# Phase A of the gated-delta mixer: projection order, key-normalisation pipeline, buffer counts and deferred SiLU depth reworked

A Trainium2 kernel in Tile, reviewed for correctness before it was run.

## The reference

~~~python
import math
import jax, jax.numpy as jnp
from jax import lax
import numpy as np
D_MODEL = 1024
BATCH = 1
SEQ = 1024
DEPTH = 2
DEC_BATCH = 8
DEC_SEQ = 8
PAST_LEN = 8192
PAGE_SIZE = 128
N_MIXERS = 2
N_A = (DEPTH + N_MIXERS - 1) // N_MIXERS
N_B = DEPTH // N_MIXERS
N_META = 16
EPS = 1e-6
GDN_HEADS = 8
GDN_DK = 128
GDN_DV = 128
GDN_KEY = GDN_HEADS * GDN_DK
GDN_VAL = GDN_HEADS * GDN_DV
GDN_CONV_CH = 2 * GDN_KEY + GDN_VAL
GDN_PROJ = GDN_CONV_CH + GDN_VAL + 2 * GDN_HEADS
GDN_CONV_W = 4
GDN_CHUNK = 64
POOL_WINDOWS = (2, 4, 8, 16)
POOL_GROUPS = 4
POOL_GW = D_MODEL // POOL_GROUPS
POOL_BUF = max(POOL_WINDOWS) - 1
D_FF = 2816
FFN_CONV_W = 3
kernel_name = 'gdn_pool_convffn_hybrid_step'
def rmsnorm(x, w):
    xf = x.astype(jnp.float32)
    y = xf * lax.rsqrt(jnp.mean(xf * xf, axis=-1, keepdims=True) + EPS)
    return (y * w.astype(jnp.float32)).astype(x.dtype)
def l2norm(x):
    return x * lax.rsqrt(jnp.sum(x * x, axis=-1, keepdims=True) + EPS)
def causal_dwconv(prev, x, w):
    width = w.shape[0]
    L = x.shape[1]
    xcat = jnp.concatenate([prev.astype(x.dtype), x], axis=1)
    out = w[0].astype(x.dtype) * xcat[:, :L]
    for j in range(1, width):
        out = out + w[j].astype(x.dtype) * xcat[:, j:j + L]
    return out, xcat[:, L:]
def _to_blocks(t, pad, chunk):
    t = jnp.pad(t, [(0, 0), (pad, 0)] + [(0, 0)] * (t.ndim - 2))
    t = t.reshape((t.shape[0], t.shape[1] // chunk, chunk) + t.shape[2:])
    return jnp.moveaxis(t, 3, 1)
def gated_delta_rule(q, k, v, g, beta, S0, chunk):
    B, L, H, _ = q.shape
    DV = v.shape[-1]
    pad = (-L) % chunk
    q, k, v, g, beta = [_to_blocks(t.astype(jnp.float32), pad, chunk) for t in (q, k, v, g, beta)]
    G = jnp.cumsum(g, axis=-1)
    idx = jnp.arange(chunk)
    causal = idx[:, None] >= idx[None, :]
    strict = idx[:, None] > idx[None, :]
    decay = jnp.exp(jnp.where(causal, G[..., :, None] - G[..., None, :], -jnp.inf))
    kk = jnp.einsum('bhnid,bhnjd->bhnij', k, k)
    lower = jnp.where(strict, beta[..., :, None] * kk * decay, 0.0)
    eye = jnp.eye(chunk, dtype=jnp.float32)
    T = lax.linalg.triangular_solve(lower + eye, jnp.broadcast_to(eye, lower.shape),
                                    left_side=True, lower=True, unit_diagonal=True)
    U = jnp.einsum('bhnij,bhnje->bhnie', T, v * beta[..., None])
    W = jnp.einsum('bhnij,bhnjd->bhnid', T, k * (beta * jnp.exp(G))[..., None])
    A = jnp.einsum('bhnid,bhnjd->bhnij', q, k) * decay
    q_dec = q * jnp.exp(G)[..., None]
    k_dec = k * jnp.exp(G[..., -1:] - G)[..., None]
    g_tot = jnp.exp(G[..., -1])
    blocks = tuple(jnp.moveaxis(t, 2, 0) for t in (U, W, A, q_dec, k_dec, g_tot))
    def step(S, blk):
        U_c, W_c, A_c, qd_c, kd_c, gt_c = blk
        v_new = U_c - jnp.einsum('bhid,bhde->bhie', W_c, S)
        o = jnp.einsum('bhid,bhde->bhie', qd_c, S) + jnp.einsum('bhij,bhje->bhie', A_c, v_new)
        S = S * gt_c[..., None, None] + jnp.einsum('bhid,bhie->bhde', kd_c, v_new)
        return S, o
    S, o = lax.scan(step, S0.astype(jnp.float32), blocks)
    o = jnp.transpose(o, (1, 0, 3, 2, 4)).reshape(B, -1, H, DV)[:, pad:]
    return o, S
def gdn_mixer(h, conv_prev, S0, w_in, conv_w, A_log, dt_bias, norm_w, w_out, chunk):
    B, L, _ = h.shape
    proj = jnp.einsum('bld,de->ble', h, w_in)
    qkv = proj[..., :GDN_CONV_CH]
    z = proj[..., GDN_CONV_CH:GDN_CONV_CH + GDN_VAL]
    b_logit = proj[..., GDN_CONV_CH + GDN_VAL:GDN_CONV_CH + GDN_VAL + GDN_HEADS]
    a_logit = proj[..., GDN_CONV_CH + GDN_VAL + GDN_HEADS:]
    qkv_c, conv_new = causal_dwconv(conv_prev, qkv, conv_w)
    qkv_c = jax.nn.silu(qkv_c.astype(jnp.float32))
    q = qkv_c[..., :GDN_KEY].reshape(B, L, GDN_HEADS, GDN_DK)
    k = qkv_c[..., GDN_KEY:2 * GDN_KEY].reshape(B, L, GDN_HEADS, GDN_DK)
    v = qkv_c[..., 2 * GDN_KEY:].reshape(B, L, GDN_HEADS, GDN_DV)
    q = l2norm(q) * (GDN_DK ** -0.5)
    k = l2norm(k)
    beta = jax.nn.sigmoid(b_logit.astype(jnp.float32))
    g = -jnp.exp(A_log.astype(jnp.float32)) * jax.nn.softplus(
        a_logit.astype(jnp.float32) + dt_bias.astype(jnp.float32))
    o, S = gated_delta_rule(q, k, v, g, beta, S0, chunk)
    o = o * lax.rsqrt(jnp.mean(o * o, axis=-1, keepdims=True) + EPS) * norm_w.astype(jnp.float32)
    o = o * jax.nn.silu(z.astype(jnp.float32)).reshape(B, L, GDN_HEADS, GDN_DV)
    out = jnp.einsum('ble,ed->bld', o.reshape(B, L, GDN_VAL).astype(h.dtype), w_out)
    return out, conv_new, S
def pool_mixer(h, prev, start_pos, w_grp, scale):
    B, L, _ = h.shape
    hcat = jnp.concatenate([prev.astype(h.dtype), h], axis=1)
    csum = jnp.cumsum(hcat.astype(jnp.float32), axis=1)
    csum = jnp.concatenate([jnp.zeros((B, 1, D_MODEL), jnp.float32), csum], axis=1)
    off = POOL_BUF + 1
    pos = start_pos + jnp.arange(L)
    hf = h.astype(jnp.float32)
    outs = []
    for gi, win in enumerate(POOL_WINDOWS):
        lo, hi = gi * POOL_GW, (gi + 1) * POOL_GW
        wsum = csum[:, off:off + L, lo:hi] - csum[:, off - win:off - win + L, lo:hi]
        cnt = jnp.minimum(win, pos + 1).astype(jnp.float32)[None, :, None]
        pooled = wsum / cnt - hf[..., lo:hi]
        outs.append(jnp.einsum('blc,ce->ble', pooled, w_grp[gi].astype(jnp.float32)))
    out = jnp.concatenate(outs, axis=-1) * scale.astype(jnp.float32)
    return out.astype(h.dtype), hcat[:, L:]
def conv_ffn(h, prev, w_up, conv_w, conv_b, w_down):
    u = jnp.einsum('bld,df->blf', h, w_up)
    uc, buf = causal_dwconv(prev, u, conv_w)
    uc = uc + conv_b.astype(uc.dtype)
    a, b = uc[..., :D_FF], uc[..., D_FF:]
    return jnp.einsum('blf,fd->bld', jax.nn.silu(a) * b, w_down), buf
def trunk(x, gdn_conv_prev, gdn_S0, pool_prev, ffn_prev, start_pos, chunk,
          norm_mix, norm_ffn, gdn_w_in, gdn_conv_w, gdn_A_log, gdn_dt_bias, gdn_norm_w, gdn_w_out,
          pool_w, pool_scale, ffn_w_up, ffn_conv_w, ffn_conv_b, ffn_w_down, norm_final):
    conv_new, S_new, pool_new, ffn_new = [], [], [], []
    for i in range(DEPTH):
        j = i // N_MIXERS
        h = rmsnorm(x, norm_mix[i])
        if i % N_MIXERS == 0:
            m, c, S = gdn_mixer(h, gdn_conv_prev[j], gdn_S0[j], gdn_w_in[j], gdn_conv_w[j],
                                gdn_A_log[j], gdn_dt_bias[j], gdn_norm_w[j], gdn_w_out[j], chunk)
            conv_new.append(c)
            S_new.append(S)
        else:
            m, pbuf = pool_mixer(h, pool_prev[j], start_pos, pool_w[j], pool_scale[j])
            pool_new.append(pbuf)
        x = x + m.astype(x.dtype)
        h = rmsnorm(x, norm_ffn[i])
        f, fbuf = conv_ffn(h, ffn_prev[i], ffn_w_up[i], ffn_conv_w[i], ffn_conv_b[i], ffn_w_down[i])
        ffn_new.append(fbuf)
        x = x + f.astype(x.dtype)
    y = rmsnorm(x, norm_final)
    return y, jnp.stack(conv_new), jnp.stack(S_new), jnp.stack(pool_new), jnp.stack(ffn_new)
def setup_inputs(seed: int = 0) -> dict:
    key = jax.random.key(seed)
    ks = jax.random.split(key, 22)
    def nrm(k, shape, s):
        return jax.random.normal(k, shape, jnp.float32) * s
    dt = jnp.exp(jax.random.uniform(ks[12], (N_A, GDN_HEADS), jnp.float32,
                                    minval=math.log(1e-3), maxval=math.log(1e-1)))
    return {
        'x_prompt': nrm(ks[0], (BATCH, SEQ, D_MODEL), 1.0),
        'x_sample': nrm(ks[1], (DEC_BATCH, DEC_SEQ, D_MODEL), 1.0),
        'state_gdn_conv': nrm(ks[2], (N_A, DEC_BATCH, GDN_CONV_W - 1, GDN_CONV_CH), 1.0),
        'state_gdn_rec': nrm(ks[3], (N_A, DEC_BATCH, GDN_HEADS, GDN_DK, GDN_DV), GDN_DK ** -0.5),
        'state_pool': nrm(ks[4], (N_B, DEC_BATCH, POOL_BUF, D_MODEL), 1.0),
        'state_ffn_conv': nrm(ks[5], (DEPTH, DEC_BATCH, FFN_CONV_W - 1, 2 * D_FF), 1.0),
        'meta_tokens': nrm(ks[6], (N_META, D_MODEL), 1.0),
        'norm_mix': 1.0 + nrm(ks[7], (DEPTH, D_MODEL), 0.02),
        'norm_ffn': 1.0 + nrm(ks[8], (DEPTH, D_MODEL), 0.02),
        'gdn_w_in': nrm(ks[9], (N_A, D_MODEL, GDN_PROJ), D_MODEL ** -0.5),
        'gdn_conv_w': nrm(ks[10], (N_A, GDN_CONV_W, GDN_CONV_CH), GDN_CONV_W ** -0.5),
        'gdn_A_log': jnp.log(jax.random.uniform(ks[11], (N_A, GDN_HEADS), jnp.float32, minval=1.0, maxval=16.0)),
        'gdn_dt_bias': dt + jnp.log(-jnp.expm1(-dt)),
        'gdn_norm_w': 1.0 + nrm(ks[13], (N_A, GDN_DV), 0.02),
        'gdn_w_out': nrm(ks[14], (N_A, GDN_VAL, D_MODEL), GDN_VAL ** -0.5),
        'pool_w': nrm(ks[15], (N_B, POOL_GROUPS, POOL_GW, POOL_GW), POOL_GW ** -0.5),
        'pool_scale': 1.0 + nrm(ks[16], (N_B, D_MODEL), 0.05),
        'ffn_w_up': nrm(ks[17], (DEPTH, D_MODEL, 2 * D_FF), D_MODEL ** -0.5),
        'ffn_conv_w': nrm(ks[18], (DEPTH, FFN_CONV_W, 2 * D_FF), FFN_CONV_W ** -0.5),
        'ffn_conv_b': nrm(ks[19], (DEPTH, 2 * D_FF), 0.01),
        'ffn_w_down': nrm(ks[20], (DEPTH, D_FF, D_MODEL), D_FF ** -0.5),
        'norm_final': 1.0 + nrm(ks[21], (D_MODEL,), 0.02),
    }
def reference(x_prompt, x_sample, state_gdn_conv, state_gdn_rec, state_pool, state_ffn_conv,
              meta_tokens, norm_mix, norm_ffn, gdn_w_in, gdn_conv_w, gdn_A_log, gdn_dt_bias,
              gdn_norm_w, gdn_w_out, pool_w, pool_scale, ffn_w_up, ffn_conv_w, ffn_conv_b,
              ffn_w_down, norm_final):
    Bp = x_prompt.shape[0]
    dtp = x_prompt.dtype
    meta = jnp.broadcast_to(meta_tokens.astype(dtp)[None], (Bp, N_META, D_MODEL))
    xp = jnp.concatenate([meta, x_prompt], axis=1)
    zc = jnp.zeros((N_A, Bp, GDN_CONV_W - 1, GDN_CONV_CH), dtp)
    zS = jnp.zeros((N_A, Bp, GDN_HEADS, GDN_DK, GDN_DV), jnp.float32)
    zp = jnp.zeros((N_B, Bp, POOL_BUF, D_MODEL), dtp)
    zf = jnp.zeros((DEPTH, Bp, FFN_CONV_W - 1, 2 * D_FF), dtp)
    yp, p_conv, p_rec, p_pool, p_ffn = trunk(
        xp, zc, zS, zp, zf, 0, GDN_CHUNK,
        norm_mix, norm_ffn, gdn_w_in, gdn_conv_w, gdn_A_log, gdn_dt_bias, gdn_norm_w, gdn_w_out,
        pool_w, pool_scale, ffn_w_up, ffn_conv_w, ffn_conv_b, ffn_w_down, norm_final)
    y_sample, s_conv, s_rec, s_pool, s_ffn = trunk(
        x_sample, state_gdn_conv, state_gdn_rec, state_pool, state_ffn_conv, PAST_LEN,
        min(GDN_CHUNK, x_sample.shape[1]),
        norm_mix, norm_ffn, gdn_w_in, gdn_conv_w, gdn_A_log, gdn_dt_bias, gdn_norm_w, gdn_w_out,
        pool_w, pool_scale, ffn_w_up, ffn_conv_w, ffn_conv_b, ffn_w_down, norm_final)
    y_prompt = yp[:, N_META:]
    return (y_prompt, y_sample, p_conv, p_rec, p_pool, p_ffn, s_conv, s_rec, s_pool, s_ffn)
_drawn_inputs = setup_inputs
def setup_inputs(seed=0):
    import zlib
    import numpy as np
    out = dict(_drawn_inputs(seed))
    spreads = {}
    factors = {'gdn_norm_w': 12.524,
     'ffn_conv_b': 6.699,
     'norm_final': 20.646,
     'norm_ffn': 2.773,
     'pool_scale': 11.184}
    for name, (base, spread) in spreads.items():
        noise = np.random.default_rng([zlib.crc32(name.encode()), seed]).standard_normal(out[name].shape)
        drawn = base * np.exp(spread * noise) if base else spread * noise
        out[name] = __import__('jax').numpy.asarray(drawn.astype(out[name].dtype))
    for name, factor in factors.items():
        out[name] = (out[name] * factor).astype(out[name].dtype)
    return out
~~~

## The kernel before

This version passed the check below.

Parts that the change does not touch are left out, as marked.

~~~python
import heapq
import itertools
from contextlib import ExitStack
import numpy as np
import concourse.bass as bass
import concourse.tile as tile
from concourse import mybir
F32 = mybir.dt.float32
F32R = mybir.dt.float32r
AF = mybir.ActivationFunctionType
ALU = mybir.AluOpType
PSUM = bass.MemoryType.PSUM
DRAM = bass.MemoryType.DRAM
P = 128
D = 1024
KT = 8
N_META = 16
SEQ = 1024
NPR = N_META + SEQ
NSEQ = 8
LS = 8
NSA = NSEQ * LS
NT = NPR + NSA
CH = 368
NCH = 3
PC2 = NPR - 2 * CH
NTP = 1152
NU = 9
H = 8
FF = 2816
NPAIR = 22
NUP = 44
EPS = 1e-6
NEG = -1e30
GROUPS = ((0, 3), (3, 3), (6, 3))
NEWTON = ((0, 3), (3, 3), (6, 2))
GW = 384
TAIL0 = 1024
INV = 2.8
NTAIL = N_META + NSA
C_NM0, C_NF0, C_NM1, C_NF1, C_NFIN, C_PSC = 0, 8, 16, 24, 32, 40
C_GCW = 48
C_GNW = 144
C_FCW = 145
C_FCB = C_FCW + 2 * NUP * 3
C_ALOG = C_FCB + 2 * NUP
C_DTB = C_ALOG + 1
NCV = C_DTB + 1
K_ONE, K_PR = 0, 128
NCK = 128 + 64
K_ID, K_MF, K_MT, K_RB = 0, 128, 256, 384
NCM = 384 + 9
class Slots:
# ... lines 54 to 57 left out
    def tick(self):
        self.t += 1
        while self.q and self.q[0][0] <= self.t:
            heapq.heappop(self.q)[2]()
    def drain(self):
        while self.q:
            self.t = max(self.t, self.q[0][0])
            heapq.heappop(self.q)[2]()
    def spawn(self, gen, prev=None):
        job = Job(gen, prev)
        def step(at):
            if not job.done:
                d = job.step()
                if d is not None:
                    self.n += 1
                    heapq.heappush(self.q, (at + d, self.n, lambda: step(at + d)))
        step(self.t)
        return job
class Job:
    def __init__(self, gen, prev=None):
        self.gen, self.done, self.prev = gen, False, prev
    def step(self):
        if self.prev and not self.prev.done:
            return 1
        d = next(self.gen, None)
        self.done = d is None
        return d
    def finish(self):
        if self.prev:
            self.prev.finish()
        while not self.done:
            self.step()
class Stream:
# ... lines 91 to 95 left out
    def need(self, i):
        while self.ns <= i:
            if self.nf == self.ns:
                self._fetch()
            self._prep()
    def prep(self, most=2):
        while most and self.ns < min(self.nf, self.low + self.bufs) \
                and self.slots.t - self.st[self.ns][1] >= self.delay:
            self._prep()
            most -= 1
# ... lines 106 to 110 left out
    def fetch(self, n=0):
        while self.nf < len(self.seq):
            if isinstance(self.seq[self.nf], tuple):
                if self.nf > self.ns or self.nf >= self.low + self.bufs:
                    break
            elif self.nf >= self.ns + (n or self.stages):
                break
            self._fetch()
    def _tiles(self):
        return [self.pool.tile([P, 512], F32R, tag=self.tag + t, name=nm, bufs=self.bufs)
                for t, nm in (("h", "whi"), ("l", "wlo"))]
    def _prep(self):
        st = self.st.pop(self.ns)[0]
        hi, lo = self._tiles()
        self.nc.scalar.copy(hi, st)
        self.nc.gpsimd.tensor_tensor(lo, st, hi.bitcast(F32), op=ALU.subtract)
        self.parts[self.ns] = (hi, lo)
        self.ns += 1
    def _fetch(self):
# ... lines 130 to 137 left out
        st = self.spare.pop() if self.spare else \
            self.pool.tile([P, 512], F32, tag=self.tag + "s", name="wst", bufs=self.stages)
# ... lines 140 to 142 left out
def weave(main, total, fillers, idle):
    fl = [[g, c, a, b, 0.0, e] for g, c, a, b, e in fillers]
    done = 0.0
    def deficit(f, x):
        return f[1] * min(1.0, (x - f[2]) / (f[3] - f[2])) - f[4]
    for cost in main:
        done += cost
        x = done / total
        blocked = []
        while True:
            live = [f for f in fl if f[0] is not None and f not in blocked and x > f[2] and deficit(f, x) > 0]
            if not live:
                break
            f = max(live, key=lambda f: deficit(f, x) / f[1])
            c = next(f[0], None)
            if c is None:
                f[0] = None
            elif not c:
                blocked.append(f)
            else:
                f[4] += c
    for f in fl:
        if f[5]:
            for _ in f[0] or ():
                idle()
def build(nc, tc, I, O, stop=None):
    es = ExitStack()
    V, A, G, T, SY = nc.vector, nc.scalar, nc.gpsimd, nc.tensor, nc.sync
    slots = Slots()
    def pool(name, bufs=1, ctx=es, space=None, side=None):
# ... lines 173 to 177 left out
        return ctx.enter_context(tc.tile_pool(name=name, bufs=bufs, **kw))
    per = pool("per")
    dr = pool("dr", space=DRAM)
    cv = per.tile([P, NCV], F32, name="cv")
    ck = per.tile([P, NCK], F32, name="ck")
    epsc = per.tile([P, 1], F32, name="epsc")
    V.memset(epsc, EPS)
    epsq = per.tile([P, 1], F32, name="epsq")
    V.memset(epsq, EPS * P * EPS)
    onec = per.tile([P, 1], F32, name="onec")
# ... lines 188 to 190 left out
    cm = mixp.tile([P, NCM], F32, name="cm")
    ident = cm[:, K_ID:K_ID + P]
    ones = ck[:, K_ONE:K_ONE + P]
    hhi = hlo = None
    over = 0
    def new_h(ctx, ov):
        nonlocal hhi, hlo, over
        hp = pool("hp", 1, ctx)
        over = ov
        hhi = hp.tile([P, KT, NT + (NCH - 1) * ov], F32R, name="hhi")
        hlo = hp.tile([P, KT, NT + (NCH - 1) * ov], F32R, name="hlo")
    def col(c):
        return cv[:, c:c + 1]
    def ck_(c):
        return slice(c * CH, (c + 1) * CH)
    def v3(a, t=P):
        return a.rearrange("p (u t) -> p u t", t=t)
    def flat(a):
        return a.rearrange("p u t -> p (u t)")
    table = [None]
    def lnexp():
        if table[0] != "ln":
            A.preload_act_table_set("natural_log_exp_and_others")
# ... lines 214 to 217 left out
    def mm3(ps, hi, lo, kts, rhi, rlo, start=True, stop=True, tick=2):
        n = len(kts)
        for j, (w, k) in enumerate(kts):
            ws = slice(w * P, (w + 1) * P)
            T.matmul(ps, hi[:, ws], rhi(k), start=start and j == 0, stop=False)
            T.matmul(ps, hi[:, ws], rlo(k), start=False, stop=False)
            T.matmul(ps, lo[:, ws], rhi(k), start=False, stop=stop and j == n - 1)
            if tick and (j + 1) % tick == 0:
                slots.tick()
    def hcol(c, a, b):
        t0 = c * (CH + over)
        return slice(t0 + a, t0 + b)
    def hview(c, a=0):
        s = hcol(c, a, CH)
        return (lambda k: hhi[:, k, s]), (lambda k: hlo[:, k, s])
    KALL = [(k, k) for k in range(KT)]
    def rstd_steps(xc, tp, psp, tag, out, pace=1):
        acc = tp.tile([P, 2, CH], F32, tag="nac", name="nac")
        sqs = []
        for i in range(4):
            sq = tp.tile([P, 2, CH], F32, tag="nsq", name="nsq")
# ... lines 239 to 241 left out
            if i:
                V.tensor_tensor(acc, sqs[0] if i == 1 else acc, sq, op=ALU.add)
        yield 2 * pace
        ss = psp.tile([P, 512], F32, tag=tag, name="ss")
# ... lines 246 to 248 left out
        r = tp.tile([P, CH], F32, tag="nr", name="nr")
        lnexp()
        A.activation(r, ss[:, :CH], AF.Ln, bias=epsc, scale=1.0 / D)
        A.activation(r, r, AF.Exp, scale=-0.5)
        out.append(r)
        yield pace
    def norm_steps(xc, wcol, c, tp, psp, tag, pace=1, pace2=1):
        out = []
        yield from rstd_steps(xc, tp, psp, tag, out, pace)
        yield from scale_steps(xc, wcol, c, tp, out[0], pace=pace2)
    def scale_steps(xc, wcol, c, tp, r, even=V, odd=G, pace=1):
        s = hcol(c, 0, CH)
        if c and over:
            for h in (hhi, hlo):
                A.copy(h[:, :, hcol(c, -over, 0)], h[:, :, hcol(c - 1, CH - over, CH)])
        late = None
        for k in range(KT):
            hf = tp.tile([P, CH], F32, tag="nhf", name="nhf")
# ... lines 267 to 270 left out
            def late(k=k, hf=hf):
                (odd if k % 2 else even).tensor_tensor(hlo[:, k, s], hf, hhi[:, k, s].bitcast(F32),
                                                       op=ALU.subtract)
            yield pace
        late()
        yield pace
    kd_d = [dr.tile([P, NTP], F32, name=f"kd{h}") for h in range(H)]
    qd_d = [dr.tile([P, NTP], F32, name=f"qd{h}") for h in range(H)]
    vd_d = [dr.tile([P, NTP], F32, name=f"vd{h}") for h in range(H)]
    zd_d = [dr.tile([P, NTP], F32, name=f"zd{h}") for h in range(H)]
    Qd_d = dr.tile([H, P, NTP], F32, name="Qd")
    Ed_d = [dr.tile([P, NTP], F32, name=f"Ed{h}") for h in range(H)]
    qb_d = dr.tile([P, 64, 64], F32, name="qb")
    xb_d = dr.tile([P, 4096], F32, name="xb")
    xt_d = dr.tile([P, 4096], F32, name="xt")
    x8_d = dr.tile([H, NTAIL, NTAIL], F32, name="x8")
    grow_d = dr.tile([H, NTP], F32, name="grow")
    brow_d = dr.tile([H, NTP], F32, name="brow")
    cols = mixp.tile([P, NU, 3, H], F32, name="cols")
    ea = ExitStack()
    new_h(ea, 0)
    aw = pool("aw", 1, ea)
    ab = pool("ab", 1, ea)
    pg = pool("apg", 4, ea, PSUM)
    px = pool("apx", 4, ea, PSUM)
    AHEAD = 4
    order = [("ba", 0), ("k", 0), ("k", 1), ("k", 2), ("v", 0), ("z", 0), ("v", 1), ("z", 1)]
    order += [("k", h) for h in range(3, H)]
    for x in ("q0 q1 z2", "q2 q3 z3", "q4 q5 z4", "q6 q7 z5", "v2 v3 v4 z6", "v5 v6 v7 z7"):
        order += [(t[0], int(t[1])) for t in x.split()]
    base = {"q": 0, "k": 8, "v": 16, "z": 24}
    tid = [32 if kd == "ba" else base[kd] + h for kd, h in order]
    half = [(i, m) for m in range(2) for i in range(AHEAD)] + [(i, m) for i in range(AHEAD, len(tid)) for m in range(2)]
    wa = Stream(nc, slots, [I["w_in"][tid[i]][:, 512 * m:512 * m + 512] for i, m in half], aw, "a", 2 * AHEAD, 4)
    cst = ab.tile([P, 24, NSEQ, 3], F32, name="cst")
    tailp = ab.tile([P, 24, 3], F32, name="tailp")
    tails = ab.tile([P, 24, NSEQ, 3], F32, name="tails")
    BACK = 4
    def conv_chunk(t, c, ps, dst):
# ... lines 310 to 313 left out
        acc = ab.tile([P, CH], F32, tag="acc", name="acc", bufs=3)
        A.activation(acc, ps[:, o:o + CH], AF.Copy, scale=w[3])
        if c == 2:
            rs = ab.tile([P, NSEQ, 3 + LS], F32, tag="raw", name="raw", bufs=3)
            G.tensor_copy(rs[:, :, 0:3], cst[:, t, :, :])
            A.copy(rs[:, :, 3:], v3(ps[:, o + n:o + CH], LS))
            A.copy(tailp[:, t, :], ps[:, o + n - 3:o + n])
        for d in (1, 2, 3):
            a = max(0, d - o)
            V.scalar_tensor_tensor(acc[:, a:n], ps[:, o + a - d:o + n - d], w[3 - d], acc[:, a:n],
                                   op0=ALU.mult, op1=ALU.add)
        if c == 2:
            as_ = v3(acc[:, n:CH], LS)
            for d in (1, 2, 3):
                V.scalar_tensor_tensor(as_, rs[:, :, 3 - d:3 - d + LS], w[3 - d], as_,
                                       op0=ALU.mult, op1=ALU.add)
            G.tensor_copy(tails[:, t, :, :], rs[:, :, LS:LS + 3])
        silus.append(lambda: silu(dst[:, b:b + CH], acc))
    silus = []
    def flush(n):
        while len(silus) > n:
            silus.pop(0)()
    busy = []
    def l2norm(dst):
        while busy:
            yield 1
        busy.append(dst)
        sq = ab.tile([P, NT], F32, tag="sq", name="sq")
        rr = ab.tile([P, NT], F32, tag="rr", name="rr")
        A.activation(sq, dst[:, :NT], AF.Square)
        yield 3
        hl = []
        for c in range(NCH):
            hl.append([kp.tile([P, CH], F32R, tag=nm, name=nm, bufs=3) for nm in ("sqh", "sql")])
            A.copy(hl[c][0], sq[:, ck_(c)])
            G.tensor_tensor(hl[c][1], sq[:, ck_(c)], hl[c][0].bitcast(F32), op=ALU.subtract)
            yield 1.5
        yield 4
        lnexp()
        for c in range(NCH):
            ss = px.tile([P, 512], F32, tag="px", name="ss")
            for j, x in enumerate(hl[c]):
                T.matmul(ss[:, :CH], ones_r, x, start=j == 0, stop=j == 1)
            A.activation(rr[:, ck_(c)], ss[:, :CH], AF.Ln, bias=epsc)
        A.activation(rr, rr, AF.Exp, scale=-0.5)
        V.tensor_tensor(dst[:, :NT], dst[:, :NT], rr, op=ALU.mult)
        busy.pop()
    kp = None
    def rows_steps(lg):
        a_ = slice(32, 40)
        R = kp.tile([P, NTP], F32, tag="Q", name="R", bufs=2)
        sm = kp.tile([P, NTP], F32, tag="E", name="sm", bufs=2)
        g = kp.tile([P, NTP], F32, tag="E", name="g", bufs=2)
        t1 = kp.tile([P, NTP], F32, tag="Gb", name="t1")[:, :NT]
        t2 = kp.tile([P, NTP], F32, tag="Bb", name="t2")[:, :NT]
        nA = ab.tile([P, 1], F32, name="nA")
        SY.dma_start(out=sm, in_=I["scanm"])
        G.memset(R, 0.0)
        G.memset(g[a_], 0.0)
        silu(R[0:8, :NT], lg[0:8, :NT], AF.Sigmoid)
        yield 2
        A.activation(t1[a_], lg[a_, :NT], AF.Abs, bias=cv[a_, C_DTB:C_DTB + 1])
        A.activation(t2[a_], lg[a_, :NT], AF.Relu, bias=cv[a_, C_DTB:C_DTB + 1])
        lnexp()
        A.activation(nA[a_], cv[a_, C_ALOG:C_ALOG + 1], AF.Exp)
        yield 1
        A.activation(t1[a_], t1[a_], AF.Exp, scale=-1.0)
        yield 1
        A.activation(t1[a_], t1[a_], AF.Ln, bias=onec[a_])
        yield 2
        V.tensor_scalar(nA[a_], nA[a_], -1.0, None, op0=ALU.mult)
        V.tensor_tensor(t1[a_], t1[a_], t2[a_], op=ALU.add)
        V.tensor_scalar(g[a_, :NT], t1[a_], nA[a_], None, op0=ALU.mult)
        V.tensor_tensor_scan(R[a_], sm[a_], g[a_], 0.0, op0=ALU.mult, op1=ALU.add)
        SY.dma_start(out=brow_d, in_=R[0:8])
        SY.dma_start(out=grow_d, in_=R[a_])
        l_ = slice(64, 72)
        Gm = v3(R[a_, 0:TAIL0])
        V.tensor_tensor(v3(R[l_, 0:TAIL0]), Gm[:, :, P - 1:P].to_broadcast([8, 8, P]), Gm, op=ALU.subtract)
        Gp = R[a_, TAIL0:NPR]
        V.tensor_tensor(R[l_, TAIL0:NPR], Gp[:, N_META - 1:N_META].to_broadcast([8, N_META]),
                        Gp, op=ALU.subtract)
        Gs = v3(R[a_, NPR:NT], LS)
        V.tensor_tensor(v3(R[l_, NPR:NT], LS), Gs[:, :, LS - 1:LS].to_broadcast([8, NSEQ, LS]), Gs,
                        op=ALU.subtract)
        yield 16
        for g0, gn in GROUPS:
            ps = px.tile([P, 3, P], F32, tag="px", name="pt")
            for u in range(gn):
                T.transpose(ps[:, u, :], R[:, (g0 + u) * P:(g0 + u + 1) * P], ident)
            pv = ps[:, :, 0:96].rearrange("p u (k x) -> p u k x", x=32)
            V.tensor_copy(cols[:, g0:g0 + gn, :, :], pv[:, :, :, 0:8])
        A.activation(cols[:, :, 2, :], cols[:, :, 2, :], AF.Exp)
        yield 1
    def k_steps(h, kT):
        while busy or not rows[0].done or h > 1 and not kj[h - 2].done:
            yield 1
        Gb = kp.tile([P, NTP], F32, tag="Gb", name="Gb")
        Bb = kp.tile([P, NTP], F32, tag="Bb", name="Bb")
        SY.dma_start(out=Gb, in_=grow_d[h:h + 1, :].partition_broadcast(P))
        SY.dma_start(out=Bb, in_=brow_d[h:h + 1, :].partition_broadcast(P))
        E = kp.tile([P, NTP], F32, tag="E", name="E", bufs=2)
        for u in range(NU):
            s = slice(u * P, (u + 1) * P)
            m = cm[:, K_MF:K_MF + P] if u < 8 else cm[:, K_MT:K_MT + P]
            V.scalar_tensor_tensor(E[:, s], Gb[:, s], cols[:, u, 1, h:h + 1], m,
                                   op0=ALU.subtract, op1=ALU.add)
        yield from l2norm(kT)
        A.activation(E, E, AF.Exp)
        Q = kp.tile([P, NU, P], F32, tag="Q", name="Q", bufs=2)
        G.tensor_tensor(flat(Q), E, Bb, op=ALU.mult)
        yield 7
        SY.dma_start(out=Ed_d[h], in_=E)
        SY.dma_start(out=kd_d[h], in_=kT)
        for g0, gn in GROUPS:
            ps = px.tile([P, 3, P], F32, tag="px", name="kk")
            for u in range(gn):
                s = slice((g0 + u) * P, (g0 + u + 1) * P)
                T.matmul(ps[:, u, :], kT[:, s], kT[:, s], start=True, stop=True)
            q = Q[:, g0:g0 + gn, :]
            V.tensor_tensor(q, ps, q, op=ALU.mult)
# ... lines 435 to 438 left out
        for a in range(2):
            b = slice(64 * a, 64 * a + 64)
            SY.dma_start(out=qb_d[64 * a + 8 * h:64 * a + 8 * h + 8].rearrange("u j t -> j u t"), in_=Q[b, 0:8, b])
        SY.dma_start(out=Qd_d[h], in_=flat(Q))
# ... lines 443 to 445 left out
    def invert(X, tmp, Qb, n, m):
        for j in range(m - 1):
            w, k = m - 1 - j, j + 1
            t = tmp[:n, 0:k * w].rearrange("p (a b) -> p a b", b=w)
            V.tensor_tensor(t, X[:n, 0:k, j:j + 1].to_broadcast([n, k, w]),
                            Qb[:n, j:j + 1, j + 1:m].to_broadcast([n, k, w]), op=ALU.mult)
            V.tensor_tensor(X[:n, 0:k, j + 1:m], X[:n, 0:k, j + 1:m], t, op=ALU.subtract)
            yield 0.13 + k * w * 0.0021
    def inverses(sp):
        Qb = sp.tile([P, 64, 64], F32, name="Qb")
        Qt = sp.tile([P, 16, 16], F32, name="Qt")
        SY.dma_start(out=Qb, in_=qb_d)
        X = sp.tile([P, 64, 64], F32, name="X")
        tb = sp.tile([P, 1024], F32, name="tb")
        t8 = tb[:NTAIL, :H * NTAIL]
        Xt = sp.tile([P, 16, 16], F32, name="Xt")
        G.memset(t8, 0.0)
        SY.dma_start(out=x8_d.rearrange("h p t -> p h t"), in_=v3(t8, NTAIL))
        for x, m in ((X, 64), (Xt, 16)):
            G.memset(x, 0.0)
            G.memset(flat(x)[:, ::m + 1], 1.0)
        yield 8.0
        nt = NTAIL // 16
        for a in range(nt):
            r = slice(16 * a, 16 * a + 16)
            SY.dma_start(out=Qt[8 * a:8 * a + 8], in_=Qd_d[:, r, TAIL0 + 16 * a:TAIL0 + 16 * a + 16])
        tt = sp.tile([P, 64], F32, name="tt")
        tail = invert(Xt, tt, Qt, 8 * nt, 16)
        for j, cost in enumerate(invert(X, tb, Qb, P, 64)):
            if j >= 8:
                cost += 2 * next(tail, 0.0)
            yield cost
        for a in range(nt):
            r = slice(16 * a, 16 * a + 16)
            SY.dma_start(out=x8_d[:, r, 16 * a:16 * a + 16], in_=Xt[8 * a:8 * a + 8])
        XT = Qb.rearrange("p b a -> p a b")
# ... lines 482 to 486 left out
        yield 1.0
    outs, oj, kj = {}, [], []
    lg = None
    rows = []
    def a_begin(i):
        kind, h = order[i]
        if kind == "k":
            if h >= 3:
                for j in rows + kj[:h - 2]:
                    j.finish()
        elif len(oj) >= 3:
            oj[-3].finish()
        outs[i] = ab.tile([P, NTP], F32, tag="ko" if kind == "k" else "oo", name="out", bufs=3)
        if kind != "ba":
            G.memset(outs[i][:, NT:], 0.0)
    def a_half(x, ps, c):
        i, m = half[x]
        wa.need(x)
        o = BACK if c and order[i][0] in "kqv" else 0
        rh, rl = hview(c, -o)
        hi, lo = wa.parts[x]
# ... lines 508 to 511 left out
        wa.fetch()
    def a_out(i, c, ps):
        kind, h = order[i]
        if kind == "ba":
            A.copy(outs[i][0:40, ck_(c)], ps[0:40, :CH])
        elif kind == "z":
            silu(outs[i][:, ck_(c)], ps[:, :CH])
        else:
            conv_chunk(tid[i], c, ps, outs[i])
            flush(1)
            return
        flush(0)
    def a_chunk(i, c):
        ps = pg.tile([P, 512], F32, tag="pg", name="ps")
        for m in range(2):
            a_half(2 * i + m, ps, c)
        a_out(i, c, ps)
    def a_first(c):
        pss = [pg.tile([P, 512], F32, tag="pg", name="ps") for i in range(AHEAD)]
        for m in range(2):
            for i in range(AHEAD):
                a_half(AHEAD * m + i, pss[i], c)
                if m:
                    a_out(i, c, pss[i])
                    if c == NCH - 1 and i == 0:
                        a_done(0)
    def a_done(i):
        kind, h = order[i]
        dst = outs.pop(i)
        if kind == "ba":
            rows.append(slots.spawn(rows_steps(dst)))
            oj.append(rows[0])
        elif kind == "k":
            kj.append(slots.spawn(k_steps(h, dst)))
        else:
            oj.append(slots.spawn(spill({"q": qd_d, "v": vd_d, "z": zd_d}[kind][h], dst)))
    with ExitStack() as en:
        np_ = pool("np", 2, en)
        class TP:
            def tile(self, shape, dt, tag, name):
                return np_.tile(shape, dt, tag=tag, name=name, bufs={"nhf": 4, "nsq": 3, "nac": 1, "nr": 2}[tag])
        tp = TP()
        xcs = []
        def xload(c, n):
            xcs.append(np_.tile([P, KT, CH], F32, tag="xc", name="xc"))
            for k in range(0, KT, n):
                SY.dma_start(out=xcs[c][:, k:k + n, :], in_=I["xT"][c][:, k:k + n, :])
        lnexp()
        SY.dma_start(out=ck, in_=I["ctab"])
        xload(0, 2)
        SY.dma_start(out=cv, in_=I["cvec"])
        for nm in ("sq", "rr"):
            t = ab.tile([P, NT], F32, tag=nm, name=nm)
# ... lines 565 to 567 left out
        wa.fetch(8)
        SY.dma_start(out=cm, in_=I["cmat"])
        SY.dma_start(out=cst, in_=I["gcs"])
        rs = [[] for c in range(NCH)]
        def rstd(c, pace=1):
            return rstd_steps(xcs[c], tp, px, "px", rs[c], pace)
        def scale(c, pace=1):
            yield from scale_steps(xcs[c], C_NM0, c, tp, rs[c][0], odd=G if c else V, pace=pace)
        first, second = Job(rstd(0)), Job(rstd(1))
        for n in range(7):
# ... lines 578 to 583 left out
        for x in range(2, 2 * AHEAD):
            job.step()
            if x % 2 and x < 7:
                second.step()
            wa.need(x)
# ... lines 589 to 592 left out
        def upto(job, n, then):
            while not job.done:
                yield n
                job.step()
            yield from then
        job = slots.spawn(upto(second, 1.6, scale(1, 0.25)))
        a_first(0)
# ... lines 600 to 603 left out
    ek = ExitStack()
    kp = pool("kp", 1, ek)
    ones_r = kp.tile([P, P], F32R, name="ones_r")
    A.copy(ones_r, ones)
    a_first(2)
    flush(0)
    for i in range(1, AHEAD):
        a_done(i)
# ... lines 612 to 615 left out
    def load(h):
        t = heads.setdefault(h, {})
        for nm in "GEqv":
            t[nm] = cl.tile([P, NTP], F32, tag="l" + nm, name="l" + nm)
        t["k"] = (c1 if h % 3 else cl).tile([P, NTP], F32, tag=f"lk{h % 3}", name="lk")
        SY.dma_start(out=t["G"], in_=grow_d[h:h + 1, :].partition_broadcast(P))
        for nm, src in (("q", qd_d), ("k", kd_d), ("E", Ed_d), ("v", vd_d)):
            SY.dma_start(out=t[nm], in_=src[h])
    def load2(h):
        t = heads.setdefault(h, {})
        t["Q"] = cl.tile([P, 8, P], F32, tag="lQ", name="lQ", bufs=2)
        t["T8"] = cl.tile([NTAIL, NTAIL], F32, tag="l8", name="l8", bufs=2)
        SY.dma_start(out=flat(t["Q"]), in_=Qd_d[h][:, 0:TAIL0])
        for a in range(2):
            b = slice(64 * a, 64 * a + 64)
            for d, src in ((Tbd, xt_d), (Xbd, xb_d)):
                SY.dma_start(out=d[b, :, b],
# ... lines 633 to 640 left out
    def flush_pend():
        while pend:
            put[1] += 1
            pend.pop(0)()
    def pause(cost, ahead=0):
        n = put[0] - ahead
        yield cost
        while put[1] < n:
            if chains:
                yield 0
            else:
                flush_pend()
    def newton(h, psp, tag):
        Q = heads[h]["Q"]
        def mm(g0, gn, lh, rh):
            ps = psp.tile([P, 3, P], F32, tag=tag, name="nw")
# ... lines 657 to 660 left out
        for g0, gn in NEWTON:
            m = cl.tile([P, 3, P], F32, tag="nm", name="nm", bufs=3)[:, :gn, :]
            ps = mm(g0, gn, Q[:, g0:g0 + gn, :], Tbd[:, g0:g0 + gn, :])
            later_on(lambda m=m, ps=ps: A.copy(m, ps))
            ms.append(m)
            yield from pause(0.22 * gn)
        for (g0, gn), m in zip(NEWTON, ms):
            g = slice(g0, g0 + gn)
            p2 = mm(g0, gn, m, Xbd[:, g, :])
            later_on(lambda g=g, p2=p2: V.scalar_tensor_tensor(Q[:, g, :], Xbd[:, g, :], 2.0, p2,
                                                               op0=ALU.mult, op1=ALU.subtract))
            yield from pause(0.22 * gn)
    def after_inverses():
        nonlocal cl, Xbd, Tbd
        yield 12
        sub.close()
        cl = pool("cl", 1, es_l, side="right")
        Xbd = cl.tile([P, 8, P], F32, name="Xbd")
        Tbd = cl.tile([P, 8, P], F32, name="Tbd")
# ... lines 680 to 684 left out
        yield 10
        yield from newton(0, px, "px")
    def background(budget):
        nonlocal bg
        credit[0] += budget
        while bg and credit[0] > 0:
            c = next(bg, None)
            if c is None:
# ... lines 693 to 697 left out
    credit = [0.0]
    for i in range(AHEAD, len(order)):
        a_begin(i)
        for c in range(NCH):
            a_chunk(i, c)
            if c == 0 and i > AHEAD:
                a_done(i - 1)
            if bg is None and len(kj) == H and kj[-1].done:
                ek.close()
                sub = ExitStack()
                bg = inverses(pool("sp", 1, sub))
            if bg:
                background(INV)
    a_done(len(order) - 1)
    while bg:
        background(9.0)
    slots.drain()
# ... lines 715 to 723 left out
    xT = xp.tile([P, KT, NT], F32, name="xT")
    cw = pool("cw", 1)
    NG = 6
    ENDS = ((2, 6), (6, 2))
    units, items = [], []
    wdl = [(None, 2 * p + j, m) for p in range(H // 2) for m in range(2) for j in range(2)]
    for l, (m0, m1) in enumerate(ENDS):
        for p0, p1 in ((0, m0), (m0, NPAIR - m1), (NPAIR - m1, NPAIR)):
            prs = range(p0, p1)
# ... lines 733 to 739 left out
            for c in range(NCH):
                there = prs[::-1] if c % 2 else prs
                units += [(l, i, hf, c) for i in there for hf in range(2)]
                for k in range(0, len(prs), 2):
                    if k or c == 0:
                        i = min(there[k:k + 2])
                        w = []
# ... lines 747 to 750 left out
    ends = {}
    for x, (l, prs, c, w) in enumerate(items):
        ends[l, c] = x
    wul, utile = [], []
    for l, i, hf, c in units:
        if (l, i, hf) not in wul[-2:]:
            wul.append((l, i, hf))
        utile.append(len(wul) - 1 if wul[-1] == (l, i, hf) else len(wul) - 2)
# ... lines 759 to 761 left out
    for l, i in turn:
        for hf in (0, 1, None):
            src = I["w_dn"][l, i] if hf is None else I["w_up"][l, i + NPAIR * hf]
            for m in range(2):
                raw[l, i, hf, m] = src[:, 512 * m:512 * m + 512]
                d = dr.tile([P, 2, 512], F32, name=f"ws{l}_{i}_{hf}_{m}")
# ... lines 768 to 774 left out
    def gtile(nm):
        return cw.tile([P, GW], F32R, tag=nm, name=nm, bufs=NG)
# ... lines 777 to 783 left out
    ones_r = c1.tile([P, P], F32R, name="ones_r")
    A.copy(ones_r, ones)
    kdm = c1.tile([NTAIL, NU, P], F32, name="kdm")
    S2 = [c1.tile([P, P], F32, name=f"S{i}") for i in range(2)]
    passed = [0] * H
    oready = {}
    def prep(h):
        t = heads[h]
        Gb = t["G"]
        eGl = c2.tile([P, 17], F32, tag="eGl", name="eGl", bufs=3)
# ... lines 794 to 798 left out
        for gi, (g0, gn) in enumerate(GROUPS):
# ... lines 800 to 802 left out
            def tl(nm):
                return c2.tile([P, gn, P], F32, tag=nm, name=nm, bufs=5)
            E = v3(t["E"][:, s])
            eG = c1.tile([P, 3, P], F32, tag="eG", name="eG", bufs=2)
            kq, q2 = tl("kq"), tl("q2")
            def scaled():
# ... lines 809 to 811 left out
                if gi == 2:
                    t["qk"] = c2.tile([P, 2, NTAIL], F32, tag="qk", name="qk")
# ... lines 814 to 816 left out
            AT = tl("AT")
            ps = pq.tile([P, 3, P], F32, tag="pq", name="qk")
# ... lines 819 to 823 left out
            for nm, src, ci in (("kd", "k", 2), ("bv", "v", 0)):
                pt = pq.tile([P, 3, P], F32, tag="pq", name="tr")
# ... lines 826 to 835 left out
    def zload(h, gs):
        for g in gs:
            z = heads[h]["z", g] = c1.tile([P, GW], F32, tag="lz", name="lz", bufs=5)
            SY.dma_start(out=z, in_=zd_d[h][:, g * GW:(g + 1) * GW])
    later = Slots()
    pc4 = pc.tile([P, 4, P], F32, name="pc4")
    pcs = [pc4[:, i, :] for i in range(4)]
    npc = itertools.cycle(range(4))
    def gated(h, gi, op):
# ... lines 845 to 848 left out
        sq = c2.tile([P, GW], F32, tag="osq", name="osq")[:, :n]
        osb = c2.tile([P, GW], F32, tag="osb", name="osb")[:, :n]
# ... lines 851 to 855 left out
        hl = [c1.tile([P, GW], F32R, tag=nm, name=nm)[:, :n] for nm in ("sqh", "sql")]
# ... lines 857 to 859 left out
        ss = pq.tile([P, 512], F32, tag="pq", name="ss")
# ... lines 861 to 881 left out
    def chain(h):
        t = heads[h]
        eGl = t["eGl"]
        Sall = t["S"] = c1.tile([P, NU, P], F32, tag="Sall", name="Sall", bufs=2)
        SY.dma_start(out=Sall[:, 1:, :], in_=I["srec"][h])
        S = None
        for gi, (g0, gn) in enumerate(GROUPS):
            op = po.tile([P, 3, P], F32, tag="po", name="op")
# ... lines 890 to 893 left out
            for u in range(min(gn, 8 - g0)):
                c = g0 + u
                R = bv[:, u, :]
                if c > 0:
                    pp = pcs[next(npc)]
                    T.matmul(pp, t["k"][:, c * P:(c + 1) * P], S, start=True, stop=True)
                    R = c2.tile([P, P], F32, tag="R", name="R")
# ... lines 901 to 906 left out
                vn = c2.tile([P, P], F32, tag="vn", name="vn")
# ... lines 908 to 917 left out
                S = Sn
# ... lines 919 to 932 left out
    def tail(h, op):
# ... lines 934 to 939 left out
        pp = pq.tile([P, 3 * P], F32, tag="pq", name="pp")
# ... lines 941 to 943 left out
        kqS = c2.tile([P, 2 * n], F32, tag="osb", name="kqS")
        A.copy(kqS, pp[:, :2 * n])
        yield 2
        pp = pq.tile([P, 3 * P], F32, tag="pq", name="pp")
        T.transpose(pp[:n, :P], kqS[:, n:], ident)
        T.matmul(op[:, u, :n], ident, kqS[:, :n], start=True, stop=False)
        R = c2.tile([P, P], F32, tag="R", name="R")
        V.scalar_tensor_tensor(R[:n], pp[:n, :P], cols[:n, 8, 1, h:h + 1], bv[:n, u, :], op0=ALU.mult, op1=ALU.add)
        yield 1
        pv = pq.tile([P, 3 * P], F32, tag="pq", name="pv")
        T.matmul(pv[:n, :P], t["T8"], R[:n], start=True, stop=True)
        vn = c2.tile([P, P], F32, tag="vn", name="vn")
# ... lines 956 to 961 left out
        for i in range(3):
            pS = pq.tile([P, 3 * P], F32, tag="pq", name="pS")
# ... lines 964 to 975 left out
    class CT:
        def __init__(self):
            self.got = {}
        def tile(self, shape, dt, tag, name):
            if tag == "nr":
                return cw.tile(shape, dt, tag="nr", name=name, bufs=1)
            n = self.got.setdefault(tag, [])
            at = {"nac": "G", "nsq": "qv"}[tag]
            if len(n) < len(at):
                t = cl.tile([P, NTP], F32, tag="l" + at[len(n)], name=name)
# ... lines 986 to 1058 left out
    def wbank():
        pl, tag = next(banks)
        return pl.tile([P, 512], F32, tag=tag, name="wo")
# ... lines 1062 to 1087 left out
    class FT:
        def tile(self, shape, dt, tag, name):
            if tag == "nr":
                return cw.tile(shape, dt, tag="nr", name=name, bufs=1)
            return f2.tile(shape, dt, tag="sw" if tag == "nac" else tag, name=name,
# ... lines 1093 to 1098 left out
    def presplit():
        todo = list(split)
        st = []
        def load(x):
            if x < len(todo):
                st.append(f2.tile([P, 512], F32, tag="wpl", name="wst"))
# ... lines 1105 to 1108 left out
        for x, k in enumerate(todo):
            t = st.pop(0)
            hi = f2.tile([P, 512], F32R, tag="sw", name="whi")
            lo = f2.tile([P, 512], F32R, tag="nsq", name="wlo")
# ... lines 1113 to 1122 left out
    def conv(l, n, c, ps, acc):
# ... lines 1124 to 1128 left out
        if c == 2:
            rs = f2.tile([P, NSEQ, 2 + LS], F32, tag="raw", name="raw", bufs=3)
# ... lines 1131 to 1145 left out
    def up(pos):
# ... lines 1147 to 1149 left out
        ps = pl.tile([P, 512], F32, tag=tag, name="up")
# ... lines 1151 to 1161 left out
        acc = f2.tile([P, CH], F32, tag=f"acc{hf}", name="acc", bufs=3 - hf)
# ... lines 1163 to 1173 left out
    LAG = 2
    def downs():
        for x, (l, prs, c, w) in enumerate(items):
# ... lines 1177 to 1186 left out
            for m in range(KT):
                ws_ = w[m // 4]
                wd.need(ws_[-1])
                ps = pd.tile([P, 512], F32, tag="pd", name="dn")
# ... lines 1191 to 1214 left out
    HB = 15
    C2W = HB + PC2 + NSEQ * (HB + LS)
    hist = f1.tile([P, KT, HB], F32, name="hist")
    G.memset(hist, 0.0)
    ready = {}
    def mixer_steps(c):
# ... lines 1221 to 1223 left out
        def wload(g):
            wt[g] = f2.tile([P, 512], F32, tag="wpl", name="wpl")
            SY.dma_start(out=wt[g], in_=I["w_pool"][g // 2][:, 512 * (g % 2):512 * (g % 2) + 512])
        psts = {}
        def pload(k):
            psts[k] = f2.tile([P, NSEQ, HB], F32, tag="pst", name="pst")
# ... lines 1230 to 1238 left out
        L = HB + CH if c < 2 else C2W
        s = ck_(c)
        pls = []
        def mix(g):
            for m in range(2):
                k = 2 * g + m
                ps = pd.tile([P, 512], F32, tag="pd", name="pool")
# ... lines 1246 to 1253 left out
        def begin(k):
            if k < KT:
                hbs[k] = flat(f2.tile([P, 2, CH], F32, tag="nsq", name="hb"))[:, :C2W]
                A.copy(hbs[k][:, 0:HB], hist[:, k, :])
        begin(0)
        for g in range(4):
            win = 2 << g
            k0 = 2 * g
            for k in (k0, k0 + 1):
# ... lines 1263 to 1276 left out
                while w < win:
                    s_new = flat(f2.tile([P, 2, CH], F32, tag="sw", name="sw"))[:, :C2W]
# ... lines 1279 to 1286 left out
                pl = f2.tile([P, CH], F32, tag="nhf", name="pl", bufs=3)
# ... lines 1288 to 1307 left out
    def fin(c):
# ... lines 1309 to 1311 left out
        ss = None
        def add(k):
            if end:
                T.matmul(ss[:, :CH], ones, sqs[k], start=k == 0, stop=k == KT - 1)
            elif k:
                V.tensor_tensor(acc, acc if k > 1 else sqs[0], sqs[k], op=ALU.add)
        if end:
            x2 = f2.tile([P, 2, CH], F32, tag="sw", name="xw")
            xw = {5: f2.tile([P, 512], F32, tag="wpl", name="xw")[:, :CH], 6: x2[:, 0, :], 7: x2[:, 1, :]}
            ss = pg.tile([P, 512], F32, tag="pg", name="ss")
        else:
            acc = f2.tile([P, 2, CH], F32, tag="nsq", name="acc")[:, 0, :]
        for k in range(KT):
            sq = f2.tile([P, CH], F32, tag="nhf", name="sq", bufs=3)
# ... lines 1326 to 1341 left out
    def fin_steps(c, acc):
        yield 6
        ss = pd.tile([P, 512], F32, tag="pd", name="ss")
# ... lines 1345 to 1347 left out
    def fin_scale(c, ss, xw, parts):
        s = ck_(c)
        r = cw.tile([P, CH], F32, tag="nr", name="r", bufs=1)
# ... lines 1351 to 1381 left out
    for pos, (l, i, hf, c) in enumerate(units):
# ... lines 1383 to 1385 left out
        if (l, c) not in begun:
            begun.add((l, c))
            if c == 0:
                tps[l] = f1.tile([P, NUP, 2], F32, tag="ftp", name="ftp")
                fsts[l] = f1.tile([P, NUP, NSEQ, 2], F32, tag="fst", name="fst")
                fsos[l] = f1.tile([P, NUP, NSEQ, 2], F32, tag="fso", name="fso")
# ... lines 1392 to 1418 left out
_F = np.float32
# ... lines 1420 to 1482 left out
_OUT = {
# ... lines 1484 to 1511 left out
def program(arrays, stop=None):
    import concourse.bacc as bacc
    nc = bacc.Bacc("TRN2", target_bir_lowering=False, num_devices=1)
    I = {n: nc.dram_tensor("i_" + n, a.shape, F32, kind="ExternalInput").ap() for n, a in arrays.items()}
    O = {n: nc.dram_tensor("o_" + n, s, F32, kind="ExternalOutput").ap() for n, s in _OUT.items()}
# ... lines 1517 to 1527 left out
~~~

## The change

The change lets the first key heads start their L2 norm before the decay rows are known, so the row scan and the norms overlap. The key projections finish one item earlier and the z projections are spread between the q projections, which starts the triangular inverses sooner and evens out ScalarE work. The Gb and Bb tiles get two buffers, the zero block for `x8_d` gets its own tile, and up to two convolution SiLUs may stay deferred within an item. The per-chunk inverse budget is lowered to match the longer stretch.

~~~diff
--- before.py
+++ after.py
@@ -35,9 +35,9 @@
 GROUPS = ((0, 3), (3, 3), (6, 3))
 NEWTON = ((0, 3), (3, 3), (6, 2))
 GW = 384
 TAIL0 = 1024
-INV = 2.8
+INV = 2.6
 NTAIL = N_META + NSA
 C_NM0, C_NF0, C_NM1, C_NF1, C_NFIN, C_PSC = 0, 8, 16, 24, 32, 40
 C_GCW = 48
 C_GNW = 144
@@ -293,12 +293,11 @@
     ab = pool("ab", 1, ea)
     pg = pool("apg", 4, ea, PSUM)
     px = pool("apx", 4, ea, PSUM)
     AHEAD = 4
-    order = [("ba", 0), ("k", 0), ("k", 1), ("k", 2), ("v", 0), ("z", 0), ("v", 1), ("z", 1)]
+    order = [("ba", 0), ("k", 0), ("k", 1), ("k", 2), ("v", 0), ("v", 1), ("v", 2)]
     order += [("k", h) for h in range(3, H)]
-    for x in ("q0 q1 z2", "q2 q3 z3", "q4 q5 z4", "q6 q7 z5", "v2 v3 v4 z6", "v5 v6 v7 z7"):
-        order += [(t[0], int(t[1])) for t in x.split()]
+    order += [(t[0], int(t[1])) for t in "q0 q1 z0 q2 z1 q3 z2 q4 z3 q5 z4 q6 z5 q7 z6 v3 z7 v4 v5 v6 v7".split()]
     base = {"q": 0, "k": 8, "v": 16, "z": 24}
     tid = [32 if kd == "ba" else base[kd] + h for kd, h in order]
     half = [(i, m) for m in range(2) for i in range(AHEAD)] + [(i, m) for i in range(AHEAD, len(tid)) for m in range(2)]
     wa = Stream(nc, slots, [I["w_in"][tid[i]][:, 512 * m:512 * m + 512] for i, m in half], aw, "a", 2 * AHEAD, 4)
@@ -363,10 +362,10 @@
         a_ = slice(32, 40)
         R = kp.tile([P, NTP], F32, tag="Q", name="R", bufs=2)
         sm = kp.tile([P, NTP], F32, tag="E", name="sm", bufs=2)
         g = kp.tile([P, NTP], F32, tag="E", name="g", bufs=2)
-        t1 = kp.tile([P, NTP], F32, tag="Gb", name="t1")[:, :NT]
-        t2 = kp.tile([P, NTP], F32, tag="Bb", name="t2")[:, :NT]
+        t1 = kp.tile([P, NTP], F32, tag="Gb", name="t1", bufs=2)[:, :NT]
+        t2 = kp.tile([P, NTP], F32, tag="Bb", name="t2", bufs=2)[:, :NT]
         nA = ab.tile([P, 1], F32, name="nA")
         SY.dma_start(out=sm, in_=I["scanm"])
         G.memset(R, 0.0)
         G.memset(g[a_], 0.0)
@@ -405,21 +404,37 @@
             V.tensor_copy(cols[:, g0:g0 + gn, :, :], pv[:, :, :, 0:8])
         A.activation(cols[:, :, 2, :], cols[:, :, 2, :], AF.Exp)
         yield 1
     def k_steps(h, kT):
-        while busy or not rows[0].done or h > 1 and not kj[h - 2].done:
+        while busy or h > 1 and not kj[h - 2].done:
             yield 1
-        Gb = kp.tile([P, NTP], F32, tag="Gb", name="Gb")
-        Bb = kp.tile([P, NTP], F32, tag="Bb", name="Bb")
-        SY.dma_start(out=Gb, in_=grow_d[h:h + 1, :].partition_broadcast(P))
-        SY.dma_start(out=Bb, in_=brow_d[h:h + 1, :].partition_broadcast(P))
-        E = kp.tile([P, NTP], F32, tag="E", name="E", bufs=2)
-        for u in range(NU):
-            s = slice(u * P, (u + 1) * P)
-            m = cm[:, K_MF:K_MF + P] if u < 8 else cm[:, K_MT:K_MT + P]
-            V.scalar_tensor_tensor(E[:, s], Gb[:, s], cols[:, u, 1, h:h + 1], m,
-                                   op0=ALU.subtract, op1=ALU.add)
-        yield from l2norm(kT)
+        Gb = Bb = E = None
+        def rows_load():
+            nonlocal Gb, Bb, E
+            Gb, Bb, E = [kp.tile([P, NTP], F32, tag=nm, name=nm, bufs=2) for nm in ("Gb", "Bb", "E")]
+            SY.dma_start(out=Gb, in_=grow_d[h:h + 1, :].partition_broadcast(P))
+            SY.dma_start(out=Bb, in_=brow_d[h:h + 1, :].partition_broadcast(P))
+        def decay():
+            for u in range(NU):
+                s = slice(u * P, (u + 1) * P)
+                m = cm[:, K_MF:K_MF + P] if u < 8 else cm[:, K_MT:K_MT + P]
+                V.scalar_tensor_tensor(E[:, s], Gb[:, s], cols[:, u, 1, h:h + 1], m,
+                                       op0=ALU.subtract, op1=ALU.add)
+        known = rows[0].done
+        if known:
+            rows_load()
+        for n, d in enumerate(l2norm(kT)):
+            yield d
+            if n == 3 and known:
+                decay()
+        if not known:
+            while not rows[0].done:
+                yield 1
+            rows_load()
+            yield 7
+            decay()
+            yield 4
+            lnexp()
         A.activation(E, E, AF.Exp)
         Q = kp.tile([P, NU, P], F32, tag="Q", name="Q", bufs=2)
         G.tensor_tensor(flat(Q), E, Bb, op=ALU.mult)
         yield 7
@@ -456,9 +471,9 @@
         Qt = sp.tile([P, 16, 16], F32, name="Qt")
         SY.dma_start(out=Qb, in_=qb_d)
         X = sp.tile([P, 64, 64], F32, name="X")
         tb = sp.tile([P, 1024], F32, name="tb")
-        t8 = tb[:NTAIL, :H * NTAIL]
+        t8 = sp.tile([NTAIL, H * NTAIL], F32, name="t8")
         Xt = sp.tile([P, 16, 16], F32, name="Xt")
         G.memset(t8, 0.0)
         SY.dma_start(out=x8_d.rearrange("h p t -> p h t"), in_=v3(t8, NTAIL))
         for x, m in ((X, 64), (Xt, 16)):
@@ -517,9 +532,9 @@
         elif kind == "z":
             silu(outs[i][:, ck_(c)], ps[:, :CH])
         else:
             conv_chunk(tid[i], c, ps, outs[i])
-            flush(1)
+            flush(2 if c else 1)
             return
         flush(0)
     def a_chunk(i, c):
         ps = pg.tile([P, 512], F32, tag="pg", name="ps")
~~~

## The check

The check is the build for the chip, then a run in the instruction-level simulator with its race detector on. The run must end, and the outputs must be finite and agree with the reference within bounds. The ways it can end:

A. it passes
B. a data race: two accesses to the same memory (SBUF, PSUM or DRAM) that nothing orders, a PSUM bank conflict among them
C. a semaphore race: a wait that different increments can meet, or an increment or clear that is not ordered with a wait and can change what the wait sees
D. deadlock or hang: instructions wait on each other for ever, whether the build finds the cycle, the simulator stops, or the run times out
E. NaN or inf turns up in an output or on the way
F. wrong values: finite, but they differ from the reference by more than the check allows
G. a read of memory that was never written or still holds another tile's data, or an access out of bounds
H. the build refuses the kernel: no space, an operand or instruction that the hardware rules do not allow, or a check of the builder such as low-precision accumulation
I. the chip stops the program with an error

## The review, before the run

**Order list.** The new list has 7 + 5 + 21 = 33 entries: ba, eight k, eight v, eight q and eight z. `tid` and `half` are derived from it, so weights and outputs stay matched. `q0` and `v0` come before the inverses end, so `load(0)` reads DRAM that has been written.

**Key jobs.** `k_steps` no longer waits for `rows[0].done` before `l2norm`. Head 0 takes `busy` at spawn. Heads 1 and 2 poll in heap order, so 1 precedes 2. `a_begin(7)` finishes `rows` before `kj[0]`, so `while not rows[0].done` cannot spin for ever.

In `l2norm` the yields are 3, 1.5, 1.5, 1.5, 4, so `n == 3` is reached and `decay()` always runs on the known path. On the other path `lnexp()` is called again before `Exp`. Both are sound.

**Slots in kp.**
- E goes `sm, g, E0, E1, E2`, and head 2 waits for `kj[0]`, so two slots suffice.
- Gb goes `t1, Gb0, Gb1`, and the last accesses of `t1` are emitted before `rows` is done.
- Q is unchanged in count.
- `ko` has three slots, and `k3` waits for `kj[0]`.

**Space.** In bytes per partition: hp is 70,656, aw about 40,960, ab about 46,900, and kp grows by 9,216 to about 46,200. With the small constant pools this is about 210,000. The SBUF page of the Trainium skill gives about 208 KiB usable, which is 212,992. It is tight but seems to fit. The sp pool with its own `t8` is about 41,700 and takes kp's place.

**acc slots.** `acc` has `bufs=3`. With two SiLUs pending, the next acc is the third live tile, and the one before those has already been read. This is safe.

**oo slots.** `v2` at index 6 reuses the slot of `lg`, whose last reads in `rows_steps` are emitted two ticks after spawn. The old order had the same distance.

**Deferred SiLUs against a_done.** This is the place that deserves the least trust. `conv_chunk` only appends `silus.append(lambda: silu(dst[:, b:b + CH], acc))`, so `dst` is written when `flush` pops the lambda.

Between items the count is right. After chunk 2 the lambdas of chunks 1 and 2 wait. The next item's chunk 0 calls `flush(1)` if it is a convolution or `flush(0)` if it is z, so both are out before `a_done(i - 1)`.

The last item has no successor. The old list ended in `z7`, whose `a_out` reaches `flush(0)`. The new list ends in `v4 v5 v6 v7`. Tracing v7:
- c=0: `flush(1)` leaves [c0].
- c=1: `flush(2)` leaves [c0, c1].
- c=2: `flush(2)` emits c0 and leaves [c1, c2].

The loop then ends and `a_done(len(order) - 1)` spawns `spill` of v7 into `vd_d[7]`. After it come only `while bg: background(9.0)` and `slots.drain()`, with no `flush(0)`. A flush in the hidden lines after `slots.drain()` would come too late, because the spill has been emitted by then.

The `oo` tile of v7 is therefore written only in columns 0–367 (c0) and 1104–1151 (the memset). Columns 368–1103 still hold an earlier `oo` tile's bytes. The spill DMA fills `vd_d[7]`, a `[P, NTP]` tile, and so reads that range. Tile orders accesses that exist and cannot supply a missing write. The simulator should refuse the read. If it did not, head 7's values would be wrong for most tokens.

**Numerics.** Formulas and dtypes are unchanged. The `INV` change only paces the background work, which the final loop completes.

Chances: A 6%, B 2%, C 1%, D 3%, E 2%, F 6%, G 75%, H 4%, I 1%.

Forecast: G.

## The result

The version read memory that it had not written, or went out of bounds.

~~~text
RuntimeError: Attempt to read data for sbuf tensor out_4688 (id: 502) accessed memory that's potentially conflicting with
  - out_4350 (line 514, 
~~~

## The repair

A later version passed the same check. Against the failing version:

~~~diff
--- before.py
+++ after.py
@@ -717,18 +717,19 @@
             a_chunk(i, c)
             if c == 0 and i > AHEAD:
                 a_done(i - 1)
             if bg is None and len(kj) == H and kj[-1].done:
                 ek.close()
                 sub = ExitStack()
                 bg = inverses(pool("sp", 1, sub))
             if bg:
                 background(INV)
+    flush(0)
     a_done(len(order) - 1)
     while bg:
         background(9.0)
     slots.drain()
     SY.dma_start(out=O["gconv_p"], in_=tailp)
     SY.dma_start(out=O["gconv_s"], in_=tails)
     if stop == "A":
         es_l.close()
         ea.close()
~~~

## Why

**The fault.** `conv_chunk` does not write its output tile. It ends in `silus.append(lambda: silu(dst[:, b:b + CH], acc))`, and the write is emitted only when `flush` pops that lambda. A tile is therefore complete only if later calls pop all of its lambdas before its consumer is emitted.

Before the change, the list ended in `z7`. A z item goes through `a_out` to `flush(0)`, so nothing was pending when `a_done(len(order) - 1)` ran. The new list ends in `v4 v5 v6 v7`, so the last item is a convolution. No next item exists to push its lambdas out.

**Order of events for v7**, with `flush(2 if c else 1)`:
- Chunk 0 appends its lambda, and `flush(1)` leaves that one pending.
- Chunk 1 appends, and `flush(2)` leaves chunks 0 and 1.
- Chunk 2 appends, and `flush(2)` pops chunk 0 and leaves chunks 1 and 2.
- The loop ends, and `a_done(len(order) - 1)` spawns `spill` of the tile into `vd_d[7]`.
- The lines that follow are `while bg: background(9.0)` and `slots.drain()`, with no flush printed among them.

With CH = 368, the tile has been written in columns 0–367 by chunk 0 and in columns 1104–1151 by `G.memset(outs[i][:, NT:], 0.0)`. Columns 368–1103 have had no write under this tile. The slot is one of three that rotate under the tag `oo`, so those bytes still belong to an earlier `out` tile.

**The message.** It reports a read of `out_4688` that conflicts with `out_4350 (line 514, `. Counting from the printed line markers, `outs[i] = ab.tile(` is line 499 before the change. The hunks above it add 15 lines, which gives 514. That places `out_4350` in `a_begin`; `out_4688` carries the name that the same line gives, which fits one output tile being read over another's bytes.

**Two edits, one cause.** The new order suffices by itself: the old `flush(1)` would still have left chunk 2 of v7 pending (not run). The deeper queue widens the hole from one chunk to two. The deeper queue under the old order would have been emptied by `z7` (not run).

**The repair.** It is one line, `flush(0)` before `a_done(len(order) - 1)`. It emits the writes of chunks 1 and 2 before the spill exists, so Tile sees them as the producers of that read. This is a cure, since the missing data is now written. Nothing else differs in the version that passed, so the Gb and Bb buffers, `t8`, the `k_steps` rewrite and `INV` are not the cause.

**Not settled.** The message is cut off, so it does not say which head or which earlier item the two tiles belong to. The body of `spill` is left out, so the exact moment of its DMA is not shown.

## On a chip

By the code, it would do harm: the spill would copy an earlier tile's columns 368–1103 into `vd_d[7]`, and head 7's values would be wrong for most tokens. Nothing shown suggests that a chip tracks which tile owns SBUF bytes, so no error would be expected. This rests on the code alone and was not run.

## The review in hindsight

The forecast was G, and the cause named was the right one. The deciding step was to ask who empties the `silus` queue after the last item: "The last item has no successor. The old list ended in `z7`, whose `a_out` reaches `flush(0)`." The chunk-by-chunk count for v7 then gave the exact unwritten range, and the review said that Tile "cannot supply a missing write".

One small gap is real. The review traced v7 only with the new depth and did not separate the two edits. Under the old `flush(1)`, one chunk of v7 would also have stayed pending, so the reordering alone carries the fault and the depth only enlarges it.

Its dismissal of the other suspicions, among them slot counts, SBUF space and the `k_steps` paths, is supported by the repaired version, which passed with all of those edits in place.

## What to carry to other kernels

When writes are deferred in a queue that later work drains, check the last item separately: no later item follows to drain it, so some other call, such as an explicit full flush, must emit its writes before its consumer. A reordering of a work list can break this without touching the queue, if the old last item happened to be one that drained it. For each deferred write, find the call that emits it, and check that this call comes in code order before the instruction that reads the data.
